# A change to a kernel

A Trainium2 kernel in raw Bass. Each change is traced through the code before it is run; then its result is given, and at the end why.

## The inputs

From the reference program:

~~~python
D_MODEL = 1024
BATCH = 1
SEQ = 128
DEPTH = 1
DEC_BATCH = 1
DEC_SEQ = 512
PAST_LEN = 128
GRID_W = 64
M_HEADS = 8
M_DK = 64
M_DV = 128
M_WIDTH = M_HEADS * M_DV
CHUNK = 64
A_HEADS = 16
KV_HEADS = 4
GROUP = A_HEADS // KV_HEADS
HEAD_DIM = 64
A_WIDTH = A_HEADS * HEAD_DIM
ROPE_THETA = 10000.0
Q_BLOCK = 128
D_FF = 2816
N_MOD = 9
EPS = 1e-6
MIX_SIZES = (M_HEADS * M_DK, M_HEADS * M_DK, M_WIDTH, M_WIDTH, 4 * M_HEADS,
             A_WIDTH, KV_HEADS * HEAD_DIM, KV_HEADS * HEAD_DIM, 2 * D_MODEL)
D_PROJ = sum(MIX_SIZES)
kernel_name = "hybrid_mlstm_gqa_flow_step"
_drawn_inputs = setup_inputs
def setup_inputs(seed: int = 0) -> dict:
    key = jax.random.key(seed)
    ks = jax.random.split(key, 24)
    nrm = jax.random.normal
    f_bias_base = jnp.stack([jnp.zeros((M_HEADS,)), jnp.linspace(3.0, 6.0, M_HEADS)])
    return {
        "x_prompt": nrm(ks[0], (BATCH, SEQ, D_MODEL), jnp.float32),
        "x_sample": nrm(ks[1], (DEC_BATCH, DEC_SEQ, D_MODEL), jnp.float32),
        "c": nrm(ks[2], (DEC_BATCH, D_MODEL), jnp.float32),
        "cache_k": nrm(ks[3], (DEC_BATCH, DEPTH, PAST_LEN, KV_HEADS, HEAD_DIM), jnp.float32),
        "cache_v": nrm(ks[4], (DEC_BATCH, DEPTH, PAST_LEN, KV_HEADS, HEAD_DIM), jnp.float32),
        "state_C": 0.5 * nrm(ks[5], (DEC_BATCH, DEPTH, 2, M_HEADS, M_DK, M_DV), jnp.float32),
        "state_n": 0.5 * nrm(ks[6], (DEC_BATCH, DEPTH, 2, M_HEADS, M_DK), jnp.float32),
        "state_m": 0.5 * nrm(ks[7], (DEC_BATCH, DEPTH, 2, M_HEADS), jnp.float32),
        "c_ctx": nrm(ks[8], (D_MODEL,), jnp.float32),
        "w_mod": 0.5 * D_MODEL ** -0.5 * nrm(ks[9], (DEPTH, D_MODEL, N_MOD * D_MODEL), jnp.float32),
        "b_mod": 0.02 * nrm(ks[10], (DEPTH, N_MOD * D_MODEL), jnp.float32),
        "norm_pre": 1.0 + 0.05 * nrm(ks[11], (DEPTH, 3, D_MODEL), jnp.float32),
        "norm_post": 1.0 + 0.05 * nrm(ks[12], (DEPTH, 3, D_MODEL), jnp.float32),
        "ffn_w_in": D_MODEL ** -0.5 * nrm(ks[13], (DEPTH, 2, D_MODEL, 2 * D_FF), jnp.float32),
        "ffn_w_out": D_FF ** -0.5 * nrm(ks[14], (DEPTH, 2, D_FF, D_MODEL), jnp.float32),
        "w_in_mix": D_MODEL ** -0.5 * nrm(ks[15], (DEPTH, D_MODEL, D_PROJ), jnp.float32),
        "mlstm_gate_bias": f_bias_base + 0.1 * nrm(ks[16], (DEPTH, 2, 2, M_HEADS), jnp.float32),
        "mlstm_norm": 1.0 + 0.05 * nrm(ks[17], (DEPTH, M_WIDTH), jnp.float32),
        "qk_norm": 1.0 + 0.05 * nrm(ks[18], (DEPTH, 2, HEAD_DIM), jnp.float32),
        "w_branch_m": M_WIDTH ** -0.5 * nrm(ks[19], (DEPTH, M_WIDTH, D_MODEL), jnp.float32),
        "w_branch_a": A_WIDTH ** -0.5 * nrm(ks[20], (DEPTH, A_WIDTH, D_MODEL), jnp.float32),
        "w_out": D_MODEL ** -0.5 * nrm(ks[21], (DEPTH, D_MODEL, D_MODEL), jnp.float32),
    }
def setup_inputs(seed=0):
    import zlib
    import numpy as np
    out = dict(_drawn_inputs(seed))
    spreads = {}
    factors = {'cache_k': 4.358,
     'cache_v': 3.71,
     'state_C': 4.986,
     'state_n': 8.0,
     'state_m': 8.0,
     'norm_post': 2.973,
     'mlstm_norm': 4.148}
    for name, (base, spread) in spreads.items():
        noise = np.random.default_rng([zlib.crc32(name.encode()), seed]).standard_normal(out[name].shape)
        drawn = base * np.exp(spread * noise) if base else spread * noise
        out[name] = __import__('jax').numpy.asarray(drawn.astype(out[name].dtype))
    for name, factor in factors.items():
        out[name] = (out[name] * factor).astype(out[name].dtype)
    return out
~~~

## The kernel

This version passes the check below. Parts that the changes do not touch are left out, as marked.

~~~python
from contextlib import ExitStack
import numpy as np
import concourse.bass as bass
from concourse import mybir
F32 = mybir.dt.float32
F32R = mybir.dt.float32r
ALU = mybir.AluOpType
ACT = mybir.ActivationFunctionType
AX = mybir.AxisListType
P = 128
D = 1024
KC = D // P
TP, TS = 128, 512
N = TP + TS
# ... lines 15 to 17 left out
NT = N // P
# ... lines 19 to 23 left out
H, DK, DV = 8, 64, 128
# ... lines 25 to 29 left out
MOD_W = MOD_T * P
MOD_FIRST = 2 * KC // MOD_T
# ... lines 32 to 37 left out
HCOLS = (slice(0, HALF), slice(HALF, N))
HGROUPS = (((0, slice(0, TP)), (1, slice(TP, HALF))), ((1, slice(HALF, N)),))
L_GATE, L_MQ, L_MK, L_MV, L_MO, L_GM, L_GA, L_AV, L_AK, L_AQ, L_BM, L_BA, L_OUT, L_END = np.cumsum(
# ... lines 41 to 47 left out
ROW_M, ROW_END = 2 + 2 * NT + 4 + 7, 2 + 2 * NT + 4 + 7 + 4 + 3
QK = L_BM - L_AK
NKC = L_AQ - L_AK
UNITS = NT * 4
ORDER, FILL = [], []
for i in range(KC):
    ORDER += [(1 + n // KC, n % KC) for n in range(4 * i, 4 * i + 4)] + [(0, i)]
    FILL += [4 * i, 4 * i + 1, 4 * i + 2, 4 * i + 3, None]
# ... lines 56 to 62 stand in the diff
def n_sum(l, m, h=0):
    return KC - 2 + 9 * l + m + (3 * h if m >= SPLIT_U else 0)
def n_yin(l, m, h=0):
    return 12 * l + m + 1 + (4 * h if m >= SPLIT_U else 0)
# ... lines 67 to 78 left out
def build(nc, a):
    ctx = ExitStack()
    with ctx:
        def sem(name):
            return ctx.enter_context(nc.semaphore(name))
        def at(name, shape, dt, offset):
            return nc.alloc_sbuf_tensor_at(name, shape, dt, offset=offset)
        row = N * 4
        cur = [-(-nc.sbuf_base // 64) * 64]
        def place(name, shape, dt=F32):
            t = at(name, shape, dt, cur[0])
# ... lines 90 to 96 stand in the diff
        pre_s = place("pre_s", [P, 3, KC, 2])
        post_s = place("post_s", [P, 3, KC, 2])
        gbias = place("gbias", [H, 4])
        m0 = place("m0", [H, 2])
        epsc = place("epsc", [P, 2])
        x_at = cur[0]
# ... lines 103 to 111 left out
        sb = [place(f"sb{s}", [P, N]) for s in range(2)]
        sq_at = cur[0]
        sq = [place(f"sq{s}", [P, N]) for s in range(2)]
# ... lines 115 to 118 left out
        y = at("y", [P, KC, N], F32, r1)
        g_hi = at("g_hi", [P, PHASES[0], N], F32R, r2)
        g_lo = at("g_lo", [P, PHASES[0], N], F32R, r2 + KC * row)
        mw_at = r2 + 2 * KC * row
        mw = at("mw", [P, KC, MOD_W], F32, mw_at)
        macc = at("macc", [P, 2, MOD_W], F32, mw_at + KC * MOD_W * 4)
        mw0 = [at(f"mw0_{s}", [P, KC, MOD_W], F32, r1 + s * KC * MOD_W * 4) for s in range(MOD_FIRST)]
        xhi = [at(f"xhi{s}", [P, KC, P], F32R, mw_at + s * KC * P * 4) for s in range(2)]
        xlo = [at(f"xlo{s}", [P, KC, P], F32R, mw_at + (2 + s) * KC * P * 4) for s in range(2)]
        xq = at("xq", [P, 4, HALF], F32, r3 + PHASES[2] * row)
        xtok = at("xtok", [P, NT, D], F32, h_at)
        vrow = at("vrow", [P, P], F32, r1 + MOD_FIRST * KC * MOD_W * 4)
# ... lines 131 to 137 stand in the diff
        gb = at("gb", [H, 2, N], F32, r1 + 10240)
        gm = at("gm", [H, 2, N], F32, r1 + 15360)
        hm = at("hm", [P, H, N], F32, r1)
        mq = at("mq", [P, 4, N], F32, r2)
        mk = at("mk", [P, 4, N], F32, r2 + 4 * row)
        cur[0] = r3
        vt = place("vt", [P, NT, H, DV + 1])
        cs = place("cs", [P, 2, NT - 1, 4, DV + 1])
        tk = place("tk", [P, 3, NT, 2, H])
        ab = place("ab", [P, 4, 2 * NT])
        m_in = place("m_in", [H, 2, NT])
        nml = place("nml", [H, 2, NT])
# ... lines 150 to 152 left out
        ss = place("ss", [P, 2, 2])
# ... lines 154 to 158 left out
        hmt = at("hmt", [P, 2, 2, P], F32, sb_at + 2560)
# ... lines 160 to 170 left out
        a_hi = at("a_hi", [P, KC, N], F32R, r2)
        a_lo = at("a_lo", [P, KC, N], F32R, r1)
        m_hi = at("m_hi", [P, KC, N], F32R, h_at)
        yg = at("yg", [P, KC, N], F32, h_at + KC * row)
        m_lo = at("m_lo", [P, KC, N], F32R, r3)
        assert max(end_m, end_a, r3 + 2 * KC * row, mw_at + (KC + 2) * MOD_W * 4) <= nc.sbuf_usable_end
# ... lines 177 to 185 stand in the diff
        def qk(n):
            return ak[:, n, :] if n < NKC else aq[:, n - NKC, :]
        def both(slot):
            return psum[:, 2 * slot:2 * slot + 2, 0:HALF]
# ... lines 190 to 197 left out
        ld_small, ld_row, ld_x = sem("ld_small"), sem("ld_row"), [sem(f"ld_x{c}") for c in range(NT)]
# ... lines 199 to 214 left out
        h0_done, h0_ev = sem("h0_done"), sem("h0_ev")
        pre_t, pre_h, h_rdy = sem("pre_t"), sem("pre_h"), sem("h_rdy")
        pre_hi = [sem("pre_hi0"), sem("pre_hi1")]
        post_t, x_upd = sem("post_t"), sem("x_upd")
# ... lines 219 to 224 stand in the diff
        m_spread, front, e_min, e_exp, s_in = (sem(n) for n in ("m_spread", "front", "e_min", "e_exp", "s_in"))
        nums, den_s, hm_in, ss_in, hm_sc, hm_t, hm_ev = (
            sem(n) for n in ("nums", "den_s", "hm_in", "ss_in", "hm_sc", "hm_t", "hm_ev"))
        qk_st, qk_rb, qk_rs = sem("qk_st"), sem("qk_rb"), sem("qk_rs")
# ... lines 229 to 243 left out
        def _(sp):
            def load(t, src, nk=KC):
                sp.wait_ge(raw_free, t.n + 1)
                sp.dma_start(raw[t.raw][:, 0:nk, :].rearrange("p k c -> p (k c)"), src).then_inc(raw_in[t.raw], 16)
            def load_mod(n, part):
# ... lines 249 to 251 left out
                src = pick(a["w_mod"][:, :, lo * MOD_W:hi * MOD_W], MOD_FIRST + n)
                sp.dma_start(mw[:, lo:hi, :].rearrange("p k c -> p (k c)"), src).then_inc(mod_in[part], 16)
            def pick(tiles, n):
                if isinstance(n, int):
                    return tiles[n]
                return tiles[bass.ds(n, 1)].rearrange("o p c -> p (o c)")
            sp.dma_start(vrow[:, :], a["vec_rows"][0:P]).then_inc(ld_small, 16)
            sp.dma_start(vrow2[:, :], a["vec_rows"][P:V_N]).then_inc(ld_small, 16)
            sp.dma_start(cst[:, :], a["cst"]).then_inc(ld_small, 16)
            for c in range(NT):
                src = a["x_prompt"][0] if c == 0 else a["x_sample"][0, (c - 1) * P:c * P]
                sp.dma_start(xtok[:, c, :], src).then_inc(ld_x[c], 16)
            for s in range(MOD_FIRST):
# ... lines 265 to 271 stand in the diff
                it = 0
                j0 = 0
                for p, nj in enumerate(PHASES):
                    def ahead(n, u):
# ... lines 276 to 285 left out
                    def load_out(i):
                        for u in range(4):
                            src = a["w_ffn_out"][:, :, j0 * P:(j0 + nj) * P]
# ... lines 289 to 352 left out
            sp.dma_start(av[:, NT, :], a["cache_v"]).then_inc(ck_in, 16)
# ... lines 354 to 360 left out
            for hh in range(2):
                sp.dma_start(ak[hh * HD:(hh + 1) * HD, NKC:2 * NKC, :],
                             ak[(1 - hh) * HD:(2 - hh) * HD, 0:NKC, :]).then_inc(ak_sw, 16)
# ... lines 364 to 378 left out
            for c in (0, 1, 2, 3, 4):
# ... lines 380 to 386 left out
                dst = a["o_yp"][0] if c == 0 else a["o_ys"][0, (c - 1) * P:c * P]
                sp.dma_start(dst, otok[c][:, :]).then_inc(out_st, 16)
            sp.wait_ge(out_st, 16 * NT)
        @block.tensor
        def _(pe):
            mm, tp = pe.matmul, pe.transpose
            def project(t, nk, hi, lo, ready=None, first=0, ks=None):
# ... lines 394 to 398 left out
                for k in ks or range(nk):
                    if ready is not None:
                        pe.wait_ge(ready, first + k + 1)
# ... lines 402 to 409 left out
            def project_two(t0, t1, ready, first, hs=(0, 1)):
# ... lines 411 to 413 left out
                for step in range(KC + LAG):
                    if step < KC:
                        pe.wait_ge(ready, first + step + 1)
# ... lines 417 to 472 left out
            def half_stats(l, h, ks):
                for k in ks:
                    pe.wait_ge(sq_in, n_half(l, h, k))
                    mm(half_out(2, h), ones_d, xq[:, k % 4, :], start=(k == 0), stop=(k == KC - 1)).then_inc(stat_mm, 1)
# ... lines 477 to 515 left out
            tp(psum[:, 6, P:V_N], vrow2[:, :], ident[0:V_N - P, 0:V_N - P]).then_inc(vec_t, 1)
# ... lines 517 to 578 left out
            def turn(jb):
# ... lines 580 to 584 left out
                else:
                    pe.wait_ge(tok_ev, 2)
                src = mk[:, jb, :] if jb < 4 else sa[jb % 2][:, :]
                for c in range(NT):
                    last = tp(flat(2 + jb % 2)[:, c * P:(c + 1) * P], src[:, c * P:(c + 1) * P], ident)
                last.then_inc(tr_done, 1)
            def turn_gates():
                pe.wait_ge(row_a, 6)
                pe.wait_ge(row_d, ROW_END)
                for q, src in enumerate((gi, gf, gm)):
                    for c in range(NT):
                        for d in range(2):
# ... lines 597 to 604 stand in the diff
            for l in range(2, L_MO):
                gemm(l)
                if l == L_MK + 1:
                    turn_gates()
                if l == L_MK + 2:
                    turn(0)
                if l >= L_MK + 2:
                    turn(l - L_MK - 1)
            half_gemm(0)
            turn(11)
            for s, (d, c) in enumerate(STATES):
# ... lines 616 to 622 left out
                for g in range(H):
                    j, hh = g // 2, g % 2
                    last = mm(psum[hh * DK:(hh + 1) * DK, 4 + 2 * (s % 2) + j // 2, (j % 2) * (DV + 1):(j % 2 + 1) * (DV + 1)],
                              sa[s % 2][:, g * DK:(g + 1) * DK], vt[:, c, g, :], start=True, stop=True)
                last.then_inc(kv_done, 1)
            def spread_m(n):
# ... lines 629 to 649 stand in the diff
                    last = mm(psum[:, 5 + hh, 0:P], mk[half, j, tok], mq[half, j, tok], start=True, stop=True)
                last.then_inc(front, 1)
            def nums_of(n):
                c, j = n // 4, n % 4
# ... lines 654 to 656 left out
                for d in range(2):
                    for part in ((0, 1) if d == 0 else (1, 0)):
                        for hh in range(2):
                            half = slice(hh * DK, (hh + 1) * DK)
                            out = psum[:, hh, d * (DV + 1):(d + 1) * (DV + 1)]
# ... lines 662 to 688 left out
            def qk_stats(n):
# ... lines 690 to 696 left out
                mm(psum[:, 6, :], swap, qk(n)[:, TP:N], start=True, stop=True).then_inc(qk_st, 1)
# ... lines 698 to 756 left out
            def values(k):
# ... lines 758 to 760 left out
                tiles = [0] if c == 0 else list(range(1, NT + 1))
# ... lines 762 to 815 left out
        def _(act):
            fn, copy = act.activation, act.copy
            def split(t, to=None, after=None):
                act.wait_ge(raw_in[t.raw], 16 * (t.quad + 1))
                act.wait_ge(tile_done, t.n + 1 if after is None else after)
                copy((to or whi[t.slot])[:, :, :], raw[t.raw][:, :, :]).then_inc(w_hi, 1)
            def done(t):
                act.wait_ge(tile_done, t.n + 3)
            def inv_root(n):
                fn(halves(rb[:, :]), both(2), ACT.Ln, bias=epsc[:, 0:1]).then_inc(rb_ln, 1)
                act.wait_ge(rb_ln, n + 1)
                fn(rb[:, :], rb[:, :], ACT.Exp, scale=-0.5).then_inc(rb_ready, 1)
# ... lines 828 to 830 left out
            def square_y(l, m, t, h=None):
                if l == 1:
                    act.wait_ge(*((h0_done, 4 * l + m - 3) if h == 0 else (tile_done, t.n + 3)))
                    src = both(t.slot) if h is None else half_out(t.slot, h)
                    dst = halves(yg[:, m, :]) if h is None else yg[:, m, HCOLS[h]]
                    copy(dst, src).then_inc(h0_ev if h == 0 else ev[t.slot], 1)
# ... lines 837 to 843 left out
                fn(sq[m % 2][:, cols], yl_[:, m, cols], ACT.Square).then_inc(ysq_in, 1)
# ... lines 845 to 848 left out
            def half_root(h, ln, out, n):
                fn(rb[:, HCOLS[h]], half_out(2, h), ACT.Ln, bias=epsc[:, 0:1]).then_inc(ln, 1)
                act.wait_ge(ln, n)
                fn(rb[:, HCOLS[h]], rb[:, HCOLS[h]], ACT.Exp, scale=-0.5).then_inc(out, 1)
# ... lines 853 to 858 left out
            def square_x(l, h, ks):
                for k in ks:
# ... lines 861 to 863 left out
                    fn(xq[:, k % 4, :], x[:, k, HCOLS[h]], ACT.Square).then_inc(sq_in, 1)
            def half_normed(l, h):
                for k in range(KC):
# ... lines 867 to 876 left out
                    if k % 2 == 0:
                        act.wait_ge(pre_h, n)
                        copy(h_hi[:, k, HCOLS[h]], sb[k % 2][:, HCOLS[h]]).then_inc(pre_hi[0], 1)
# ... lines 880 to 911 left out
            def normed(l):
                for k in range(KC):
# ... lines 914 to 920 left out
                    if k % 2 == 0:
                        act.wait_ge(pre_h, 8 * l + k + 1)
                        copy(h_hi[:, k, :], sb[k % 2][:, :]).then_inc(pre_hi[0], 1)
            act.wait_ge(v_ready, 1)
            fn(silc[:, :, :], vT[:, V_CC:V_QG].rearrange("p (g k) -> p g k", g=2), ACT.Silu).then_inc(silc_ready, 1)
            for k in range(0, KC, 2):
                act.wait_ge(x_t, k + 1)
                copy(x[:, k, :], flat(0)[:, 0:N]).then_inc(x_ev[0], 1)
            act.wait_ge(eps_in, 2)
            act.preload_act_table_set(LN_EXP)
            for k in range(KC):
                act.wait_ge(x_ev[k % 2], k // 2 + 1)
                reuse(0, k)
                fn(sq[k % 2][:, :], x[:, k, :], ACT.Square).then_inc(ysq_in, 1)
# ... lines 935 to 940 left out
            def ffn(f, base):
                j0 = 0
                for p, nj in enumerate(PHASES):
                    with act.Fori(0, nj // 2) as i:
                        for u in range(4):
                            t = Tile(base + u, i)
                            s = t.c // 2 % 2
                            if u % 2 == 0:
                                done(t)
                                fn(halves(sa[s][:, :]), both(t.slot), ACT.Silu).then_inc(ev[t.slot], 1)
                                split(t.plus(2))
                            else:
# ... lines 953 to 955 left out
                                copy(out, sb[s][:, :]).then_inc(g_hi_s, 1)
                    base += 2 * nj
                    def outs(t, m):
                        done(t)
                        if p == 0:
                            dst = y[:, bass.ds(m, 1), :].rearrange("p o (h n) -> p (o h) n", h=2)
                            copy(dst, both(t.slot)).then_inc(ev[t.slot], 1)
# ... lines 963 to 975 left out
            ffn(0, 0)
            for l in range(L_MO):
                t = Tile(T_MIX + l)
# ... lines 979 to 985 stand in the diff
                elif l < L_MK:
                    last = fn(halves(mq[:, l - L_MQ, :]), both(t.slot), ACT.Copy, scale=DK ** -0.5)
                elif l < L_MV:
                    last = copy(halves(mk[:, l - L_MK, :]), both(t.slot))
                else:
# ... lines 991 to 993 left out
                    last = copy(halves(sa[jb % 2][:, :]), both(t.slot))
# ... lines 995 to 997 left out
                if l == L_GATE + 1:
                    act.wait_ge(row_d, 1)
                    fn(t1[:, :, :], t1[:, :, :], ACT.Exp, scale=-1.0).then_inc(row_a, 1)
                    act.wait_ge(row_a, 1)
                    fn(t1[:, :, :], t1[:, :, :], ACT.Ln, bias=epsc[0:H, 1:2]).then_inc(row_a, 1)
                if l == L_MK:
                    act.wait_ge(row_d, ROW_END)
                    fn(ar[:, :, :], ar[:, :, :], ACT.Exp).then_inc(row_a, 1)
# ... lines 1006 to 1011 stand in the diff
                if i == 0:
                    act.wait_ge(tok_t, 2)
                if i == RING:
# ... lines 1015 to 1017 left out
                fn(halves(kept(i)[:, :]), both(t.bank), ACT.Sigmoid if i < KC else ACT.Copy).then_inc(ev[t.slot], 1)
                if RING <= i < KC:
                    act.preload_act_table_set(LN_EXP)
                split(t.plus(2))
            def exp_decay(n):
                act.wait_ge(e_min, n + 1)
                fn(sa[n % 2][:, 0:4 * P], sa[n % 2][:, 0:4 * P], ACT.Exp).then_inc(e_exp, 1)
# ... lines 1025 to 1032 stand in the diff
                act.wait_ge(ss_in, 3 * n + 2)
                fn(ss[:, n % 2, :], ss[:, n % 2, :], ACT.Exp, scale=-0.5).then_inc(ss_in, 1)
            def store_hm(n):
                c, j = n // 4, n % 4
# ... lines 1037 to 1039 left out
                for hh in range(2):
                    g = 2 * j + hh
                    last = fn(hm[:, g, c * P:(c + 1) * P], psum[:, 7, hh * P:(hh + 1) * P], ACT.Copy,
# ... lines 1043 to 1057 left out
            def high(k, dst, src, ready, count, out):
                act.wait_ge(ready, count)
                copy(dst[:, k, :], src).then_inc(out, 1)
            def inv_rms(e):
# ... lines 1062 to 1064 left out
                fn(halves(rb[:, :]), both(2), ACT.Ln, bias=epsc[:, 0:1]).then_inc(qk_rb, 1)
                act.wait_ge(qk_rb, e + 1)
                fn(rb[:, :], rb[:, :], ACT.Exp, scale=-0.5).then_inc(qk_rs, 1)
# ... lines 1068 to 1090 left out
            def take_p(k):
# ... lines 1092 to 1096 left out
                copy(sb[0][:, 0:w], psum[:, T_BANK, 0:w]).then_inc(pta, 1)
            def high_ha(k):
                c, m = ORDER[k]
                act.wait_ge(pv, k + 1)
                fn(m_hi[:, m, c * P:(c + 1) * P], psum[:, T_LAST, 2 * P:3 * P], ACT.Copy, scale=0.5).then_inc(ha_hi, 1)
            def exponentials(k, s):
# ... lines 1103 to 1107 left out
                fn(sa[s][:, 0:w], flat(s)[:, 0:w], ACT.Exp, bias=amax[:, s:s + 1],
                   accum_out=asum[:, s:s + 1]).then_inc(aexp, 1)
            def gate_of(i):
                act.wait_ge(gate_in[i % KC], 16 * (i // KC + 1))
                fn(gate[i % KC][:, :], gate[i % KC][:, :], ACT.Tanh, scale=0.5).then_inc(gate_sg, 1)
# ... lines 1113 to 1142 left out
            for c in range(2):
                act.wait_ge(ot, c + 1)
                copy(otok[c][:, :], flat((3, 0)[c])).then_inc(oe[0], 1)
            act.wait_ge(ot, 3)
            copy(otok[2][:, :], flat(1)).then_inc(oe[0], 1)
            copy(otok[4][:, 0:512], psum[:, 4, :]).then_inc(oe[0], 1)
        @block.vector
        def _(dve):
            tt, ts, stt, copy = dve.tensor_tensor, dve.tensor_scalar, dve.scalar_tensor_tensor, dve.tensor_copy
# ... lines 1152 to 1156 left out
            def split(t, hi=None, lo=None):
                dve.wait_ge(w_hi, t.n + 1)
                tt((lo or wlo[t.slot])[:, :, :], raw[t.raw][:, :, :], (hi or whi[t.slot])[:, :, :].bitcast(F32),
                   ALU.subtract).then_inc(raw_free, 1)
# ... lines 1161 to 1164 left out
            def normed(l):
                def low(k):
                    if k % 2:
                        dve.wait_ge(pre_h, 8 * l + k + 1)
                        copy(h_hi[:, k, :], sb[k % 2][:, :]).then_inc(pre_hi[1], 1)
                    dve.wait_ge(pre_hi[k % 2], 4 * l + k // 2 + 1)
                    tt(h_lo[:, k, :], sb[k % 2][:, :], h_hi[:, k, :].bitcast(F32), ALU.subtract).then_inc(h_rdy, 1)
                for k in range(KC):
                    if k >= 2:
                        dve.wait_ge(pre_h, 8 * l + k - 1)
                    tt(sa[k % 2][:, :], x[:, k, :], rb[:, :], ALU.mult).then_inc(pre_t, 1)
# ... lines 1176 to 1178 left out
            def add_square(l, m):
                dve.wait_ge(ysq_in, KC * l + m + 1)
                if m == 1:
                    tt(rb[:, :], sq[0][:, :], sq[1][:, :], ALU.add).then_inc(sq_sum, 1)
                elif m >= 2:
                    dve.wait_ge(sq_sum, (KC - 2) * l + m - 1)
                    tt(rb[:, :], rb[:, :], sq[m % 2][:, :], ALU.add).then_inc(sq_sum, 1)
            def add_y_square(l, m, h=None):
                dve.wait_ge(ysq_in, n_ysq(l, m, h or 0))
                cols = slice(0, N) if h is None else HCOLS[h]
                if m == 1:
                    dve.wait_ge(rx if l else rb_ready, 2 * l if l else 1)
                    tt(rb[:, cols], sq[0][:, cols], sq[1][:, cols], ALU.add).then_inc(sq_sum, 1)
                else:
                    dve.wait_ge(sq_sum, n_sum(l, m - 1, (h or 0) if m > SPLIT_U else 0))
                    tt(rb[:, cols], rb[:, cols], sq[m % 2][:, cols], ALU.add).then_inc(sq_sum, 1)
            def residual(l, h, ks):
                cols = HCOLS[h]
                def add(k):
                    dve.wait_ge(post_t, n_half(l, h, k))
                    tt(x[:, k, cols], x[:, k, cols], sa[k % 2][:, cols], ALU.add).then_inc(x_upd, 1)
                if ks.start == 0:
                    dve.wait_ge(ry, 2 * l + h + 1)
                for k in ks:
# ... lines 1203 to 1205 left out
                    tt(sa[k % 2][:, cols], (yg if l == 1 else y)[:, k, cols], rb[:, cols], ALU.mult).then_inc(post_t, 1)
# ... lines 1207 to 1210 left out
            def half_normed(l, h):
                cols = HCOLS[h]
                def low(k):
                    n = KC + n_half(l, h, k)
                    if k % 2:
                        dve.wait_ge(pre_h, n)
                        copy(h_hi[:, k, cols], sb[k % 2][:, cols]).then_inc(pre_hi[1], 1)
                    dve.wait_ge(pre_hi[k % 2], n // 2 + n % 2)
                    tt(h_lo[:, k, cols], sb[k % 2][:, cols], h_hi[:, k, cols].bitcast(F32), ALU.subtract).then_inc(h_rdy, 1)
                dve.wait_ge(rx, 2 * l + h + 1)
                for k in range(KC):
                    if k >= 2:
                        dve.wait_ge(pre_h, KC + n_half(l, h, k - 2))
                    tt(sa[k % 2][:, cols], x[:, k, cols], rb[:, cols], ALU.mult).then_inc(pre_t, 1)
# ... lines 1225 to 1227 left out
            def last_tiles(l, base, nxt):
                t = [Tile(base + u) for u in range(KC)]
                def take(u, h=None):
# ... lines 1231 to 1233 left out
                    if h is None:
                        tt(halves(y[:, u, :]), halves(y[:, u, :]), both(t[u].slot), ALU.add).then_inc(ev[t[u].slot], 1)
                    else:
                        tt(y[:, u, HCOLS[h]], y[:, u, HCOLS[h]], half_out(t[u].slot, h),
                           ALU.add).then_inc(ev[t[u].slot] if h else h0_ev, 1)
# ... lines 1239 to 1263 left out
                add_y_square(l, 6, 1)
                if nxt is not None:
                    split(Tile(nxt + 1))
                residual(l, 1, range(KC))
# ... lines 1268 to 1273 stand in the diff
                if which == "pre":
                    step(stt(pre_s[:, l, :, :], mod[:, (3 * l + 1) * KC:(3 * l + 2) * KC, :], 1.0,
                             per_group(V_PRE + l * KC), ALU.add, ALU.mult))
                else:
                    stt(post_s[:, l, :, :], mod[:, (3 * l + 2) * KC:(3 * l + 3) * KC, :], 0.5 if l != 1 else 1.0,
                        per_group(V_POST + l * KC), ALU.mult, ALU.mult).then_inc(post_ready, 1)
            def over_k(w, ks, done_mul, before):
                for k in ks:
                    for g in range(2):
                        acc, by = macc[:, g, :], silc[:, g, k:k + 1]
                        if k == 0:
                            last = ts(acc, w[:, k, :], by, None, ALU.mult)
# ... lines 1286 to 1295 left out
            def take_sums(lo, bank):
                bias = vT[:, bass.ds(lo, MOD_T)].rearrange("p (t o) -> p t o", o=1).broadcast_to([P, MOD_T, 2])
                stt(mod[:, bass.ds(lo, MOD_T), :], mod_out(0, bank)[:, 0:2 * MOD_T].rearrange("p (t g) -> p t g", g=2),
                    float(D), bias, ALU.mult, ALU.add).then_inc(mod_ev, 1)
# ... lines 1300 to 1303 left out
            copy(vT[:, :], psum[:, 6, 0:V_N]).then_inc(v_ready, 1)
            dve.wait_ge(v_ready, 1)
            ts(vT[:, V_QG:V_QG + 1], vT[:, V_QG:V_QG + 1], HD ** -0.5, None, ALU.mult).then_inc(v_ready, 1)
            for k in range(1, KC, 2):
                dve.wait_ge(x_t, k + 1)
                copy(x[:, k, :], flat(1)[:, 0:N]).then_inc(x_ev[1], 1)
# ... lines 1310 to 1318 left out
            first = 2 * KC
            tt(mod[:, 0:first, :], mod_out(0)[:, 0:2 * first].rearrange("p (t g) -> p t g", g=2),
               vT[:, 0:first].rearrange("p (t o) -> p t o", o=1).broadcast_to([P, first, 2]), ALU.add).then_inc(mod0_ev, 1)
# ... lines 1322 to 1324 left out
            stt(pre_s[:, 0, :, :], mod[:, KC:2 * KC, :], 1.0, per_group(V_PRE), ALU.add, ALU.mult).then_inc(mod_ready, 1)
# ... lines 1326 to 1329 left out
            def ffn(f, base):
                it = j0 = 0
                for p, nj in enumerate(PHASES):
                    def tiles_in(i, mods=True):
                        for u in range(4):
# ... lines 1335 to 1337 left out
                            if u % 2:
# ... lines 1339 to 1341 left out
                                tt(halves(sb[s][:, :]), halves(sa[s][:, :]), both(t.slot), ALU.mult).then_inc(ev[t.slot], 1)
                            if f == 0 and mods and u < 3:
                                multiply(it + i, u)
                            if u % 2:
                                dve.wait_ge(g_hi_s, NJ * f + j0 + 2 * i + u // 2 + 1)
                                jj = bass.ds(2 * i + u // 2, 1)
                                tt(g_lo[:, jj, :].rearrange("p o n -> p (o n)"), sb[s][:, :],
                                   g_hi[:, jj, :].rearrange("p o n -> p (o n)").bitcast(F32),
                                   ALU.subtract).then_inc(g_lo_s, 1)
# ... lines 1351 to 1355 left out
                        tiles_in(2, False)
                    else:
                        with dve.Fori(0, nj // 2) as i:
# ... lines 1359 to 1364 stand in the diff
                    def outs(t, m):
                        if p > 0:
                            done(t)
                            yv = y[:, bass.ds(m, 1), :].rearrange("p o (h n) -> p (o h) n", h=2)
                            tt(yv, yv, both(t.slot), ALU.add).then_inc(ev[t.slot], 1)
                    if p == len(PHASES) - 1:
                        if f == 0:
# ... lines 1372 to 1375 left out
                            stt(pre_s[:, 2, :, :], mod[:, 7 * KC:8 * KC, :], 1.0, per_group(V_PRE + 2 * KC),
                                ALU.add, ALU.mult).then_inc(mod_ready, 1)
# ... lines 1378 to 1392 left out
            def take_turned(jb):
                dve.wait_ge(tr_done, jb + 1)
                if jb < 4:
                    dst = mkt[:, :, jb * P:(jb + 1) * P]
                elif jb < 12:
                    dst = vt[:, :, jb - 4, 0:DV]
                else:
                    dst = av[:, 0:NT, (jb - 12) * P:(jb - 11) * P]
                copy(dst, flat(2 + jb % 2)[:, 0:N].rearrange("p (c t) -> p c t", c=NT)).then_inc(tr_ev, 1)
            rows = [0]
            def row_step(ins, wait=True):
                rows[0] += 1
                ins.then_inc(row_d, 1)
                if wait:
                    dve.wait_ge(row_d, rows[0])
            def forget():
                t = Tile(T_MIX)
                dve.wait_ge(ev[t.slot], t.pair + 1)
                row_step(stt(t1[:, :, :], gf[:, :, :], -1.0, gf[:, :, :], ALU.mult, ALU.max))
            def tiles(v):
                return v[:, :, :].rearrange("h d (c t) -> h (d c) t", t=P)
            def spread(v):
# ... lines 1415 to 1420 stand in the diff
                        for d in range(2):
                            seg = slice(c * P, (c + 1) * P) if d == 0 else slice((c + 1) * P - 1, c * P - 1 if c else None, -1)
                            row_step(dve.tensor_tensor_scan(gb[:, d, seg], one_row, gf[:, d, seg], 0.0, ALU.mult, ALU.add), False)
                elif part == 1:
                    for d in range(2):
                        for g, cols in GROUPS:
                            if d:
                                cols = slice(cols.stop - 1, cols.start - 1 if cols.start else None, -1)
                            row_step(dve.tensor_tensor_scan(gm[:, d, cols], gf[:, d, cols], gi[:, d, cols],
                                                            m0[:, d:d + 1] if g else 0.0, ALU.add, ALU.max), False)
                    dve.wait_ge(row_d, rows[0])
                    row_step(dve.memset(m_in[:, :, 0:1], 0.0), False)
                    row_step(copy(m_in[:, 0, 1:2], m0[:, 0:1]), False)
                    row_step(copy(m_in[:, 1, NT - 1:NT], m0[:, 1:2]), False)
                    row_step(copy(m_in[:, 0, 2:NT], gm[:, 0, 2 * P - 1:(NT - 1) * P:P]), False)
                    row_step(copy(m_in[:, 1, 1:NT - 1], gm[:, 1, 2 * P:(NT - 1) * P + 1:P]), False)
                    row_step(copy(mout[:, 0:1], gm[:, 0, TP - 1:TP]), False)
# ... lines 1438 to 1449 stand in the diff
                dve.wait_ge(tok_t, 2)
                copy(tk[:, :, :, :, :].rearrange("p q c d h -> p (q c d h)"), psum[:, 4, 0:3 * NT * 2 * H]).then_inc(tok_ev, 1)
                copy(ab[:, :, :].rearrange("p j c -> p (j c)"), psum[:, 5, 0:8 * NT]).then_inc(tok_ev, 1)
                dve.wait_ge(tok_ev, 2)
            dve.wait_ge(x_spill, 16)
            for l in range(L_MO):
                split(Tile(T_MIX + l + 2))
# ... lines 1457 to 1468 stand in the diff
                    take_turned(l - L_MK - 1)
            take_turned(11)
            dve.wait_ge(st_in, 64)
            for s in range(len(STATES) + 1):
                if s < len(STATES):
# ... lines 1474 to 1476 left out
                    w = tk[:, 1, c, d, :].rearrange("p (h o) -> p h o", o=1).broadcast_to([P, H, DK])
                    tt(sa[s % 2][:, 0:H * DK].rearrange("p (h k) -> p h k", h=H),
                       mkt[:, c, :].rearrange("p (h k) -> p h k", h=H), w, ALU.mult).then_inc(kw_in, 1)
# ... lines 1480 to 1519 left out
            def outputs(n):
# ... lines 1521 to 1525 left out
                stt(den[:, :, :], dv_, -1.0, floor, ALU.mult, ALU.max).then_inc(den_s, 1)
                dve.wait_ge(den_s, 4 * n + 1)
                tt(den[:, :, :], den[:, :, :], dv_, ALU.max).then_inc(den_s, 1)
# ... lines 1529 to 1539 left out
                tt(hmt[:, s, :, :], tmp[:, :, 0, :], tmp[:, :, 1, :], ALU.add).then_inc(hm_in, 1)
            def scale_hm(n):
                dve.wait_ge(ss_in, 3 * n + 3)
                r = ss[:, n % 2, :].rearrange("p (g o) -> p g o", o=1).broadcast_to([P, 2, DV])
                tt(hmt[:, n % 2, :, :], hmt[:, n % 2, :, :], r, ALU.mult).then_inc(hm_sc, 1)
# ... lines 1545 to 1557 left out
            def out_gate(m):
                dve.wait_ge(gate_in[m], 16)
                dve.wait_ge(hm_ev, UNITS)
                stt(hm[:, m, :], hm[:, m, :], 0.5, gate[m][:, :], ALU.mult, ALU.mult).then_inc(mg, 1)
                dve.wait_ge(mg, m + 1)
                dve.sem_inc(gate_used, 1)
            def low_m(m):
                dve.wait_ge(mg_hi, m + 1)
                tt(a_lo[:, m, :], hm[:, m, :], a_hi[:, m, :].bitcast(F32), ALU.subtract).then_inc(mg_lo, 1)
            def turn_halves(e):
                dst = qk(e)
                lat = dst[:, TP:N]
                dve.wait_ge(qk_st, e + 1)
                tt(sb[0][:, 0:TS], psum[:, 6, :], sin, ALU.mult).then_inc(rope, 1)
                tt(lat, lat, cos, ALU.mult).then_inc(rope_c, 1)
                dve.wait_ge(rope_c, 2 * e + 1)
                tt(lat, lat, sb[0][:, 0:TS], ALU.add).then_inc(rope_c, 1)
                dve.wait_ge(rope_c, 2 * e + 2)
                dve.wait_ge(qk_rs, e + 1)
                tt(dst, dst, rb[:, :], ALU.mult).then_inc(rope_out, 1)
            for l in range(L_AV, L_BM):
# ... lines 1579 to 1581 left out
                if l == L_AK + 1:
                    dve.wait_ge(ck_t, 1)
                    copy(akc[:, :, :].rearrange("p g s -> p (g s)"), psum[:, 7, :]).then_inc(ck_ev, 1)
                if l == L_AQ + 3:
                    dve.wait_ge(ck_t, 2)
                    copy(ko[:, :], psum[:, 7, 0:KVH * HD]).then_inc(ck_ev, 1)
# ... lines 1588 to 1598 left out
            def divide(k, s):
# ... lines 1600 to 1603 left out
                ts(sa[s][:, 0:w], sa[s][:, 0:w], arec[:, s:s + 1], None, ALU.mult).then_inc(p_nrm, 1)
# ... lines 1605 to 1614 left out
            def low_ha(k):
# ... lines 1616 to 1618 left out
                stt(m_lo[:, m, cols], psum[:, T_LAST, 2 * P:3 * P], 0.5, m_hi[:, m, cols].bitcast(F32),
                    ALU.mult, ALU.subtract).then_inc(ha_lo, 1)
            def take_fill(m, h):
# ... lines 1622 to 1628 left out
                stt(yg[:, m, cols], gate[m][:, cols], 1.0, psum[:, FILL_BANK, 0:HALF],
                    ALU.add, ALU.mult).then_inc(ev[t.slot] if h else half_ev, 1)
# ... lines 1631 to 1653 left out
            for l in range(L_BA, L_OUT):
# ... lines 1655 to 1662 left out
                stt(halves(sb[m % 2][:, :]), halves(g[:, :]), 1.0, both(t.slot), ALU.add, ALU.mult).then_inc(ev[t.slot], 1)
                dve.wait_ge(ev[t.slot], t.pair + 1)
                dve.sem_inc(gate_used, 1)
                tt(yg[:, m, :], yg[:, m, :], sb[m % 2][:, :], ALU.add).then_inc(y_sum, 1)
                if m >= 1:
                    dve.wait_ge(yh, m)
                    tt(a_lo[:, m - 1, :], yg[:, m - 1, :], a_hi[:, m - 1, :].bitcast(F32), ALU.subtract).then_inc(yl, 1)
            dve.wait_ge(yh, KC)
            tt(a_lo[:, KC - 1, :], yg[:, KC - 1, :], a_hi[:, KC - 1, :].bitcast(F32), ALU.subtract).then_inc(yl, 1)
# ... lines 1672 to 1674 left out
            copy(otok[3][:, :], flat(3)).then_inc(oe[1], 1)
            copy(otok[4][:, 512:D], psum[:, 5, :]).then_inc(oe[1], 1)
def constants():
    c = np.zeros((P, C_N), np.float32)
    r = np.arange(P)
    c[:, 0:P] = np.eye(P)
    c[:, P:2 * P] = 1.0 / D
    c[:, 2 * P:3 * P] = (r[:, None] // HD == r[None, :] // HD) / HD
    for p in range(P):
        if p % 32 < 16:
            c[p + 16, 3 * P + p] = -1.0
        else:
            c[p - 16, 3 * P + p] = 1.0
    c[:, 4 * P:5 * P] = np.where(r[:, None] <= r[None, :], 0.0, -1e4)
    c[:, 5 * P:6 * P] = np.where(r[:, None] >= r[None, :], 0.0, -1e4)
    tok = np.arange(TS)
    pos = np.stack([tok // GRID_W, tok % GRID_W]).astype(np.float32)
    freq = np.float32(10000.0) ** (-np.arange(16, dtype=np.float32) / np.float32(16))
# ... lines 1693 to 1705 stand in the diff
        k, n = w.shape
        w = w.reshape(k // P, P, n // P, P).transpose(2, 1, 0, 3)
        return w.reshape(n // P, P, k)
    wi = f("ffn_w_in")[0].reshape(2, D, 2, NJ, P).transpose(0, 1, 3, 2, 4).reshape(2, D, 2 * DFF)
    mix = f("w_in_mix")[0]
    sizes = (H * DK, H * DK, H * DV, H * DV, 4 * H, AH * HD, KVH * HD, KVH * HD, 2 * D)
    mq, mk, mv, mo, mg, aq, ak, av, bg = np.split(mix, np.cumsum(sizes)[:-1], axis=1)
    gates = np.tile(mg.reshape(D, 4, 1, H), (1, 1, 4, 1)).reshape(D, P)
    w_mix = np.concatenate([tiles(w) for w in (
        gates, mq, mk, mv, mo, bg, av, ak, aq, f("w_branch_m")[0], f("w_branch_a")[0], f("w_out")[0])])
    qk = f("qk_norm")[0]
    vecs = np.concatenate([
# ... lines 1718 to 1730 stand in the diff
    }
OUTS = (("o_yp", (1, TP, D)), ("o_ys", (1, TS, D)), ("o_k", (PAST, KVH * HD)), ("o_v", (PAST, KVH * HD)),
        ("o_C", (1, 1, 2, H, DK, DV)), ("o_n", (1, 1, 2, H, DK)), ("o_m", (1, 1, 2, H)))
def kernel(**inputs):
# ... lines 1735 to 1738 left out
    for name, v in lay_out(inputs).items():
        v = np.ascontiguousarray(v)
# ... lines 1741 to 1752 left out
~~~

## The check

Each version is built for the chip and then run in the instruction-level simulator with its race detector on. The run must end, and the outputs must be finite and agree with the reference within bounds. A version can fail by a data race, a semaphore race, a deadlock, NaN or inf, wrong values, a read of memory that it has not written, or a refusal by the build. The simulator fills memory that was never written with NaN and refuses most reads of bytes that still belong to an earlier tile.

## Change 1, to the kernel above

~~~diff
--- before.py
+++ after.py
@@ -56,7 +56,7 @@
 PAIRS = len(ORDER)
 STATES = ((0, 0), (1, 0), (0, 1), (1, 4), (0, 2), (1, 3), (0, 3), (1, 2))
 C_N = 6 * P + 2 * TS
-R_N = H * P + 4 * P + P
+H2 = 32 + H
 V_PRE, V_POST, V_MN, V_CC, V_QG, V_KG, V_N = 72, 96, 120, 128, 144, 145, 146
 def n_ysq(l, m, h=0):
     return KC + 12 * l + m + 1 + (4 * h if m >= SPLIT_U else 0)
@@ -90,7 +90,8 @@
             cur[0] += -(-int(np.prod(shape[1:])) * 4 // 32) * 32
             return t
         cst = place("cst", [P, C_N])
-        rowc = place("rowc", [H, R_N])
+        sels = place("sels", [H2, H * P + H * DK], F32R)
+        ones_h8 = place("ones_h8", [H, P])
         vT = place("vT", [P, V_N])
         silc = place("silc", [P, 2, KC])
         mod = place("mod", [P, NMOD * KC, 2])
@@ -131,7 +132,8 @@
         vrow2 = at("vrow2", [V_N - P, P], F32, r1 + MOD_FIRST * KC * MOD_W * 4 + 512)
         otok = [at(f"otok{s}", [P, D], F32, r2 + s * D * 4) for s in range(NT)]
         mkt = at("mkt", [P, NT, H * DK], F32, x_at)
-        nm = at("nm", [H, 2, N], F32, x_at + 10240)
+        t_pair = at("t_pair", [H2, 2, N], F32R, sq_at + row)
+        nm_pair = at("nm_pair", [H2, 2, N], F32R, x_at + 10240)
         t1 = at("t1", [H, 2, N], F32, x_at + 15360)
         gi = at("gi", [H, 2, N], F32, r1)
         gf = at("gf", [H, 2, N], F32, r1 + 5120)
@@ -177,9 +179,9 @@
         ident, ones_d, ones_h, swap = (cst[:, n * P:(n + 1) * P] for n in range(4))
         mask = [cst[:, (4 + d) * P:(5 + d) * P] for d in range(2)]
         cos, sin = cst[:, 6 * P:6 * P + TS], cst[:, 6 * P + TS:6 * P + 2 * TS]
-        sel1 = rowc[:, 0:H * P].rearrange("h (g p) -> h g p", g=H)
-        sel2 = rowc[:, H * P:H * P + 4 * P].rearrange("h (j p) -> h j p", j=4)
-        one_row = rowc[:, H * P + 4 * P:R_N]
+        sel1 = sels[:, 0:H * P].rearrange("r (g p) -> r g p", g=H)
+        one_row = ones_h8[:, :]
+        sel2 = sels[:, H * P:].rearrange("r (j p) -> r j p", j=4)
         psum = ctx.enter_context(nc.psum_tensor("psum", [P, 8, 512], F32))
         def half_out(slot, h):
             return psum[:, 2 * slot + h, 0:HALF]
@@ -219,6 +221,7 @@
         g_hi_s, g_lo_s = sem("g_hi_s"), sem("g_lo_s")
         x_spill, x_back = sem("x_spill"), sem("x_back")
         tr_done, tr_ev = sem("tr_done"), sem("tr_ev")
+        sel_in, nm_zero, nm_hi, nm_in, t_hi, t_in = (sem(n) for n in ("sel_in", "nm_zero", "nm_hi", "nm_in", "t_hi", "t_in"))
         row_d, row_a, tok_t, tok_ev = sem("row_d"), sem("row_a"), sem("tok_t"), sem("tok_ev")
         st_in, kw_in, kv_done, st_upd = sem("st_in"), sem("kw_in"), sem("kv_done"), sem("st_upd")
         ones_v = sem("ones_v")
@@ -265,7 +268,7 @@
                 sp.dma_start(mw0[s][:, :, :].rearrange("p k c -> p (k c)"), a["w_mod"][s]).then_inc(mod0_in[s], 16)
             for t in range(RAWS):
                 load(Tile(t), a["w_ffn_in"][t])
-            for src, dst in ((a["rowc"], rowc[:, :]), (a["gate_bias"], gbias[:, :]), (a["m0"], m0[:, :])):
+            for src, dst in ((a["gate_bias"], gbias[:, :]), (a["m0"], m0[:, :])):
                 sp.dma_start(dst, src).then_inc(ld_row, 16)
             sp.wait_ge(mod_done, 1)
             def ffn(f, base):
@@ -597,8 +600,9 @@
                             o = ((q * NT + c) * 2 + d) * H
                             last = tp(psum[:, 4, o:o + H], src[:, d, c * P:(c + 1) * P], ident[0:H, 0:H])
                 last.then_inc(tok_t, 1)
+                pe.wait_ge(sel_in, 3)
                 for j in range(4):
-                    last = mm(psum[:, 5, j * 2 * NT:(j + 1) * 2 * NT], sel2[:, j, :],
+                    last = mm(psum[:, 5, j * 2 * NT:(j + 1) * 2 * NT], sel2[0:H, j, :].bitcast(F32),
                               ar[:, :, :].rearrange("h d c -> h (d c)"), start=True, stop=True)
                 last.then_inc(tok_t, 1)
             first_two(0, T_MIX)
@@ -629,21 +633,23 @@
                 c, j = n // 4, n % 4
                 tok = slice(c * P, (c + 1) * P)
                 if n == 0:
-                    pe.wait_ge(tok_ev, 2)
+                    pe.wait_ge(nm_in, 1)
                     pe.wait_ge(st_upd, len(STATES))
                 else:
                     pe.wait_ge(e_min, n)
                 bc = psum[:, 4, :].rearrange("p (d g t) -> p d g t", d=2, g=2)
                 for hh in range(2):
-                    last = mm(bc[:, :, hh, :], sel1[:, 2 * j + hh, :], nm[:, :, tok], start=True, stop=True)
+                    last = mm(bc[:, :, hh, :], sel1[:, 2 * j + hh, :], nm_pair[:, :, tok], start=True, stop=True)
                 last.then_inc(m_spread, 1)
             def front_of(n):
                 c, j = n // 4, n % 4
                 tok = slice(c * P, (c + 1) * P)
                 if n >= 1:
                     pe.wait_ge(s_in, n)
+                if n == 4:
+                    pe.wait_ge(t_in, 1)
                 if c > 0:
-                    mm(psum[:, 5, P:3 * P].rearrange("p (d t) -> p d t", d=2), sel2[:, j, :], t1[:, :, tok],
+                    mm(psum[:, 5, P:3 * P].rearrange("p (d t) -> p d t", d=2), sel2[:, j, :], t_pair[:, :, tok],
                        start=True, stop=True)
                 for hh in range(2):
                     half = slice(hh * DK, (hh + 1) * DK)
@@ -979,7 +985,7 @@
                 done(t)
                 if l == L_GATE:
                     split(t.plus(2))
-                    act.wait_ge(ld_row, 48)
+                    act.wait_ge(ld_row, 32)
                     for q, dst in enumerate((gi, gf, gi, gf)):
                         last = fn(halves(dst[:, q // 2, :]), psum[32 * q:32 * q + H, 2 * t.slot:2 * t.slot + 2, 0:HALF],
                                   ACT.Identity, bias=gbias[:, q:q + 1])
@@ -1006,6 +1012,11 @@
                     fn(t1[:, :, :], t1[:, :, :], ACT.Exp).then_inc(row_a, 1)
                     fn(gf[:, :, :], gf[:, :, :], ACT.Exp).then_inc(row_a, 1)
                     fn(gm[:, :, :], gm[:, :, :], ACT.Exp, scale=-1.0).then_inc(row_a, 1)
+                if l == L_MK + 3:
+                    act.wait_ge(nm_zero, 2)
+                    copy(nm_pair[0:H, :, :], gb[:, :, :]).then_inc(nm_hi, 1)
+                if l == L_MK + 4:
+                    copy(t_pair[0:H, :, :], t1[:, :, :]).then_inc(t_hi, 1)
             def keep(i):
                 t = Tile(T_MIX + L_MO + i)
                 done(t)
@@ -1025,8 +1036,7 @@
             def squares(n):
                 act.wait_ge(hm_in, n + 1)
                 for hh in range(2):
-                    o = (2 * (n % 2) + hh) * P
-                    last = fn(sq[1][:, o:o + P], hmt[:, n % 2, hh, :], ACT.Square, accum_out=ss[:, n % 2, hh:hh + 1])
+                    last = fn(sb[hh][:, 4 * P:N], hmt[:, n % 2, hh, :], ACT.Square, accum_out=ss[:, n % 2, hh:hh + 1])
                 last.then_inc(ss_in, 1)
                 act.wait_ge(ss_in, 3 * n + 1)
                 fn(ss[:, n % 2, :], ss[:, n % 2, :], ACT.Ln, bias=epsc[:, 0:1], scale=1.0 / DV).then_inc(ss_in, 1)
@@ -1268,6 +1278,12 @@
                 if nxt is not None:
                     half_normed(l, 0)
                     half_normed(l, 1)
+            def select_rows():
+                for out, w in ((sels[:, 0:H * P], P), (sels[:, H * P:], DK)):
+                    first, second = (ident[0:H2, c:c + H].rearrange("r (h o) -> r h o", o=1).broadcast_to([H2, H, w])
+                                     for c in (0, 32))
+                    tt(out.rearrange("r (h w) -> r h w", h=H), first, second, ALU.add).then_inc(sel_in, 1)
+                dve.memset(ones_h8[:, :], 1.0).then_inc(sel_in, 1)
             def per_group(col):
                 return vT[:, col:col + KC].rearrange("p (k o) -> p k o", o=1).broadcast_to([P, KC, 2])
             def scales(l, which):
@@ -1359,6 +1375,8 @@
                             tiles_in(i)
                     it += nj // 2
                     base += 2 * nj
+                    if f == 0 and p == 1:
+                        select_rows()
                     if p > 0:
                         for q in (base - 2 * nj - 1, base - 2 * nj - 2):
                             dve.wait_ge(ev[q % 2], q // 2 + 1)
@@ -1415,6 +1433,7 @@
                 return v[:, :, :].rearrange("h d (c o) -> h (d c) o", o=1).broadcast_to([H, 2 * NT, P])
             def scans(part):
                 if part == 0:
+                    dve.wait_ge(sel_in, 3)
                     dve.wait_ge(row_a, 2)
                     row_step(stt(gf[:, :, :], gf[:, :, :], 0.0, t1[:, :, :], ALU.min, ALU.subtract))
                     for c in range(NT):
@@ -1438,12 +1457,12 @@
                     row_step(copy(mout[:, 1:2], gm[:, 1, 0:1]), False)
                     assert rows[0] == ROW_M
                 else:
-                    row_step(tt(gi[:, :, :], gi[:, :, :], gb[:, :, :], ALU.subtract), False)
-                    row_step(tt(nm[:, :, :], gb[:, :, :], gm[:, :, :], ALU.subtract))
-                    row_step(copy(nml[:, 0, :], nm[:, 0, P - 1:N:P]), False)
-                    row_step(copy(nml[:, 1, :], nm[:, 1, 0:N:P]))
+                    row_step(tt(gi[:, :, :], gi[:, :, :], gb[:, :, :], ALU.subtract))
+                    row_step(tt(gb[:, :, :], gb[:, :, :], gm[:, :, :], ALU.subtract))
+                    row_step(copy(nml[:, 0, :], gb[:, 0, P - 1:N:P]), False)
+                    row_step(copy(nml[:, 1, :], gb[:, 1, 0:N:P]))
                     row_step(tt(ar[:, :, :], m_in[:, :, :], nml[:, :, :], ALU.add), False)
-                    row_step(tt(tiles(t1), tiles(nm), spread(m_in), ALU.add), False)
+                    row_step(tt(tiles(t1), tiles(gb), spread(m_in), ALU.add), False)
                     row_step(tt(tiles(gf), tiles(gi), spread(nml), ALU.add), False)
                     assert rows[0] == ROW_END
             def take_gates():
@@ -1457,12 +1476,20 @@
                 if l == 0:
                     dve.wait_ge(tile_done, 2 + T_MIX)
                     dve.memset(vt[:, :, :, DV:DV + 1], 1.0).then_inc(ones_v, 1)
+                    ts(nm_pair[:, :, :].rearrange("h d n -> h (d n)"), cst[0:H2, 0:2 * N], 0.0, None, ALU.mult).then_inc(nm_zero, 1)
+                    ts(t_pair[:, :, :].rearrange("h d n -> h (d n)"), cst[0:H2, 0:2 * N], 0.0, None, ALU.mult).then_inc(nm_zero, 1)
                 if l == 1:
                     forget()
                 if l in (2, 3, 4):
                     scans(l - 2)
                 if l == L_MK + 1:
                     take_gates()
+                if l == L_MK + 5:
+                    dve.wait_ge(nm_hi, 1)
+                    tt(nm_pair[32:H2, :, :], gb[:, :, :], nm_pair[0:H, :, :].bitcast(F32), ALU.subtract).then_inc(nm_in, 1)
+                if l == L_MK + 7:
+                    dve.wait_ge(t_hi, 1)
+                    tt(t_pair[32:H2, :, :], t1[:, :, :], t_pair[0:H, :, :].bitcast(F32), ALU.subtract).then_inc(t_in, 1)
                 if l == L_MK + 2:
                     take_turned(0)
                 if l >= L_MK + 2:
@@ -1693,13 +1720,7 @@
     ang = pos[(r % HD) // 32] * freq[r % 16][:, None]
     c[:, 6 * P:6 * P + TS] = np.cos(ang)
     c[:, 6 * P + TS:] = np.sin(ang)
-    rc = np.zeros((H, R_N), np.float32)
-    for h in range(H):
-        rc[h, h * P:(h + 1) * P] = 1.0
-        o = H * P + (h // 2) * P + (h % 2) * DK
-        rc[h, o:o + DK] = 1.0
-    rc[:, H * P + 4 * P:] = 1.0
-    return c, rc
+    return c
 def lay_out(i):
     f = lambda n: np.asarray(i[n])
     def tiles(w, order=None):
@@ -1718,13 +1739,12 @@
         f("b_mod")[0].reshape(-1, P), f("norm_pre")[0].reshape(-1, P), f("norm_post")[0].reshape(-1, P),
         f("mlstm_norm")[0].reshape(-1, P), f("c_ctx").reshape(-1, P), f("c")[0].reshape(-1, P),
         np.concatenate([qk, qk], axis=1)])
-    cst, rowc = constants()
     return {
         "x_prompt": f("x_prompt"), "x_sample": f("x_sample"),
         "w_mod": f("w_mod")[0].reshape(KC, P, -1, MOD_W).transpose(2, 1, 0, 3).reshape(-1, P, KC * MOD_W),
         "w_ffn_in": np.concatenate([tiles(wi[0]), tiles(wi[1])]),
         "w_ffn_out": np.concatenate([tiles(f("ffn_w_out")[0, n]) for n in range(2)]),
-        "w_mix": w_mix, "vec_rows": vecs, "cst": cst, "rowc": rowc,
+        "w_mix": w_mix, "vec_rows": vecs, "cst": constants(),
         "gate_bias": f("mlstm_gate_bias")[0].reshape(4, H).T,
         "m0": f("state_m")[0, 0].T, "state_C": f("state_C"), "state_n": f("state_n"),
         "cache_k": f("cache_k").reshape(PAST, KVH * HD), "cache_v": f("cache_v").reshape(PAST, KVH * HD),
~~~

### Trace

1. The diff in order.
 - `R_N` goes and `H2 = 40` arrives.
 - `rowc` is replaced by `sels` [40, 1536] F32R and `ones_h8` [8, 128].
 - `nm` is replaced by `nm_pair` [40, 2, 640] at `x_at + 10240`. `t_pair` [40, 2, 640] is new, at `sq_at + row`.
 - `sel1`, `sel2` and `one_row` get new views, and six semaphores are added.
 - The `rowc` DMA goes, so ACT's `ld_row` count is 32.
 - PE: `sel_in` wait, `sel2[0:H]` bitcast, F32R matmuls in `spread_m` and `front_of`, waits `nm_in` and `t_in`.
 - ACT: high copies at `L_MK + 3` and `L_MK + 4`. The `squares` output moves from `sq[1]` to `sb[hh][:, 4 * P:N]`.
 - DVE: `select_rows`, a `sel_in` wait, in-place `gb`, zero fills at l = 0, low halves at l = `L_MK + 5` and `L_MK + 7`.
 - Host: `constants` returns only `c`.

2. Space. `rowc` took 1024 + 512 + 128 = 1664 words, 6656 bytes. `sels` takes 6144 and `ones_h8` 512, again 6656. Later placements do not move.

3. Selector values. `ident[0:H2, c:c + H]` for c = 0 is one at rows 0–7; for c = 32 it is one at rows 32–39. Their sum has head h at rows h and 32 + h, and zeros in rows 8–31. The first pass broadcasts to [40, 8, 128], the second to [40, 8, 64]. Head 3 in `sel2` occupies columns 192–255, that is j = 1, second half, as the removed `rc` loop had it. Increments are 1 + 1 + 1 = 3, matching both waits on 3. `ident` is in `cst`, which PE used for the vector transposes before DVE copied `vT`, so it has landed. The buffer is overlaid by no printed name.

4. `ld_row`: two DMAs remain, 2 × 16 = 32, so the changed wait is met. A further wait in left-out lines cannot be read from the page.

5. Lane rules. `nm_pair[32:H2]` starts in quadrant 1, while both inputs of that subtraction start at partition 0. The Trainium skill's VectorE hazard concerns two SBUF inputs in different quadrants; here the inputs agree. The matmuls contract 40 rows on both sides, both F32R, and every writer of those tiles writes them as F32R: `ts`, ACT `copy`, `tt`. The `ar` product uses `sel2[0:H, j, :].bitcast(F32)` with an F32 moving operand, so dtypes match there too.

6. Are rows 8–31 written before the matmul reads them? The zero fills multiply `cst[0:H2, 0:2 * N]`, 1280 of 1792 columns, finite, by 0.0. The chain is `nm_zero` 2 → ACT `nm_hi` → DVE `nm_in` → PE. For `t_pair`, ACT's copy follows the same `nm_zero` wait, then `t_hi`, then `t_in`. All 40 rows are covered.

7. Do the fills hit live data? `nm_pair` lies in x; DVE waits `x_spill` 16 before the loop. `t_pair` runs from `sq[1]` 2560 bytes beyond it. What sits there is in left-out lines 115–118. If it is `rb`, its DVE reads in `half_normed` are complete: each `low(k)` waited on `pre_h`, directly or through `pre_hi`, and `pre_h` follows `pre_t` on ACT. `squares` no longer writes `sq[1]`, so that conflict is removed deliberately.

8. Tile indices: `L_GATE` = 0, `L_MQ` = 1, `L_MK` = 5, `L_MV` = 9, `L_MO` = 17. The added steps fall at l = 8, 9 on ACT and l = 0, 10, 12 on DVE, all inside `range(L_MO)`.

9. In-place `gb`. The `gi` subtraction reads `gb` and now waits, then `gb - gm` overwrites it and waits, then `nml` and `t1` read it. The part issues 2 + 2 + 3 = 7 steps, as `ROW_END` counts (4 + 3). `turn_gates` transposes `gi`, `gf`, `gm`, never `gb`. ACT's copy at l = 8 follows its `ROW_END` wait at l = 5, so it reads the final `gb`.

10. ACT reads `t1` at l = 9 after its own `Exp` at l = 5 with no direct `row_a` wait. Is this an unordered same-engine read? At l = 9 ACT first executes `done(t)`, a `tile_done` wait on tile 9. PE reaches `gemm(9)` only after `turn_gates()` at l = 6, whose first line is `pe.wait_ge(row_a, 6)`. The increments are 2 early, then `ar`, `t1`, `gf`, `gm`, giving 6, so that wait covers the `t1` write. The path through PE orders it.

11. Deadlock. DVE at l = 10 waits for ACT's l = 8, which needs tile 8. Its weights were split at DVE l = 6. At l = 12 it waits for ACT's l = 9, tile 9, split at l = 7. Neither wait points forward; ACT's `nm_zero` comes from DVE l = 0.

12. The removed wait `tok_ev` 2 in `spread_m` guarded bank 4 against DVE's `tk` copy. `nm_in` is raised at DVE l = 10, after `take_gates` at l = 6, which itself ends with `dve.wait_ge(tok_ev, 2)`. The guard survives transitively, for bank 5 as well.

13. `front_of` first uses `t_pair` at c = 1, n = 4, exactly where `t_in` is waited. Earlier trips have c = 0 and skip it; n = 19 follows in PE order.

14. `gb` lies under `hm` (`r1 + 10240` inside 20480 bytes). `hm` is first stored from unit 0, whose `spread_m` needs `nm_in`, so both `gb` reads are over. `keep(0)` needs tile 17, split at DVE l = 15, later than l = 10 and 12.

15. `squares` dump: `sb[1]` bytes 2048–2559. `hmt` starts at `sb_at + 2560` and takes 2048 bytes, so it ends exactly where the dump starts. In `sb[0]` the dump takes columns 512–639; whether a small tile lies there is in left-out lines 154–170. The dump itself is never read, and repeated dumps stay on ACT with the `ss_in` wait between units.

16. Precision: a selector of exact ones adds high and rounded low part, the same split used for the projections. The shift `gb - gm` and `t1` keep nearly full precision.

17. Weighing. No printed line leads to a failure. The riskiest new access is the reach of `t_pair` beyond `sq[1]`, with the `sb[0]` dump next; what neighbours them is not printed. ACT's read of `t1`, the most suspicious ordering, is closed by `pe.wait_ge(row_a, 6)` before `gemm(9)`. The forecast is that the version passes.

Verdict before the run: it passes the check (chance of passing: 79 in 100).

### Result

The version passed the check. It also gave the right result on a Trainium2 chip.

## Why change 1 passed

A near version was refused by the build:

~~~text
AssertionError: memset: ap has dtype dt.float32r, which MEMSET cannot write (the compiler back end fails NEFF generation with NCC_IXCG864, an ISA check); memset a float32 bitcast of the access pattern instead, ap.bitcast(dt.float32), which fills it with the constant's float32 bits (a float32r matmul truncates the low 12 mantissa bits of whatever the tile holds)
  line 1765, in kernel: build(nc, a)
  line 1158, in build: @block.vector
  line 1477, in _: dve.memset(nm_pair[:, :, :], 0.0).then_inc(nm_zero, 1)
~~~

From that version to this one (the hunks that bear on the fault; 2 others are left out):

~~~diff
--- before.py
+++ after.py
@@ -600,4 +601,5 @@
                             last = tp(psum[:, 4, o:o + H], src[:, d, c * P:(c + 1) * P], ident[0:H, 0:H])
                 last.then_inc(tok_t, 1)
+                pe.wait_ge(sel_in, 3)
                 for j in range(4):
                     last = mm(psum[:, 5, j * 2 * NT:(j + 1) * 2 * NT], sel2[0:H, j, :].bitcast(F32),
@@ -632,5 +634,4 @@
                 tok = slice(c * P, (c + 1) * P)
                 if n == 0:
-                    pe.wait_ge(sel_in, 3)
                     pe.wait_ge(nm_in, 1)
                     pe.wait_ge(st_upd, len(STATES))
@@ -1283,5 +1284,5 @@
                                      for c in (0, 32))
                     tt(out.rearrange("r (h w) -> r h w", h=H), first, second, ALU.add).then_inc(sel_in, 1)
-                dve.memset(one_row[:, :], 1.0).then_inc(sel_in, 1)
+                dve.memset(ones_h8[:, :], 1.0).then_inc(sel_in, 1)
             def per_group(col):
                 return vT[:, col:col + KC].rearrange("p (k o) -> p k o", o=1).broadcast_to([P, KC, 2])
@@ -1433,4 +1434,5 @@
             def scans(part):
                 if part == 0:
+                    dve.wait_ge(sel_in, 3)
                     dve.wait_ge(row_a, 2)
                     row_step(stt(gf[:, :, :], gf[:, :, :], 0.0, t1[:, :, :], ALU.min, ALU.subtract))
@@ -1475,6 +1477,6 @@
                     dve.wait_ge(tile_done, 2 + T_MIX)
                     dve.memset(vt[:, :, :, DV:DV + 1], 1.0).then_inc(ones_v, 1)
-                    dve.memset(nm_pair[:, :, :], 0.0).then_inc(nm_zero, 1)
-                    dve.memset(t_pair[:, :, :], 0.0).then_inc(nm_zero, 1)
+                    ts(nm_pair[:, :, :].rearrange("h d n -> h (d n)"), cst[0:H2, 0:2 * N], 0.0, None, ALU.mult).then_inc(nm_zero, 1)
+                    ts(t_pair[:, :, :].rearrange("h d n -> h (d n)"), cst[0:H2, 0:2 * N], 0.0, None, ALU.mult).then_inc(nm_zero, 1)
                 if l == 1:
                     forget()
~~~

The easiest place to break is the zero fill of `nm_pair` and `t_pair`. Both are F32R [40, 2, 640] tiles. ACT writes rows 0–7 and DVE writes rows 32–39, so rows 8–31 hold data only if the fill puts it there, and the 40-row matmuls read them.

The line that keeps this right is `ts(nm_pair[:, :, :].rearrange("h d n -> h (d n)"), cst[0:H2, 0:2 * N], 0.0, None, ALU.mult)`, with its twin for `t_pair`. It reads 1280 of the 1792 finite columns of `cst` and writes zeros through an arithmetic instruction with an F32R output, which the build accepts.

The near version had `dve.memset(nm_pair[:, :, :], 0.0)`. The build refused it at that line, because MEMSET cannot write an access pattern of dtype float32r. This rule comes from the message. The surviving memset of `ones_h8` writes a plain F32 tile.

The near version also waited for `sel_in` only in `spread_m`, after `turn_gates` had read `sel2`, and not before the scans read `one_row`. This version waits at both places. The refusal came first, so whether those waits prevent anything is not run.

The trace in hindsight. The forecast was right. Step 6 decided it: the fills cover all 40 rows, and the chain `nm_zero`, `nm_hi`, `nm_in` orders them before PE reads. Step 5 names `ts` as an F32R writer but tests dtypes only on the matmul side; it never asks which instructions may fill an F32R tile, the rule that refused the near version. Step 3 covers the `sel_in` count of 3 and its two waits. Step 10 recounts correctly: 2 + 4 = 6 on `row_a`. Steps 7 and 15 rested on left-out lines for what lies beyond `sq[1]` and in the tail of `sb[0]`. The passing run shows no conflict there in the simulator. Step 4's doubt about an unseen `ld_row` wait is settled: the run ended.

To carry over. When a change pads a float32r tile with zeros, check that the filling instruction may write float32r: the build refuses MEMSET through an access pattern of dtype float32r (the message's cure is to memset a float32 bitcast of it), while a `tensor_scalar` multiply by 0.0 from finite data was accepted. Check too that the fill covers every row the matmul contracts.
